# A change to a kernel

A Trainium2 kernel in Tile for eight cores. Each change is traced through the code before it is run; then its result is given, and at the end why.

## The inputs

From the reference program:

~~~python
D_MODEL = 1024
BATCH = 1
SEQ = 1024
DEPTH = 2
N_HEADS = D_MODEL // 128
QK_NOPE_DIM = 64
QK_ROPE_DIM = 32
QK_HEAD_DIM = QK_NOPE_DIM + QK_ROPE_DIM
V_HEAD_DIM = 64
ATTN_WIDTH = N_HEADS * V_HEAD_DIM
Q_LORA_RANK = D_MODEL // 4
KV_LORA_RANK = D_MODEL // 4
ROPE_THETA = 10000.0
Q_BLOCK = 128
FOURIER_WIDTH = D_MODEL // 2
FOURIER_GROUP_DIM = 128
N_FOURIER_GROUPS = FOURIER_WIDTH // FOURIER_GROUP_DIM
N_BRANCHES = 2
NORM_EPS = 1e-6
IN_WIDTH = (Q_LORA_RANK + KV_LORA_RANK + QK_ROPE_DIM + ATTN_WIDTH
            + 2 * FOURIER_WIDTH + N_BRANCHES * D_MODEL)
kernel_name = "hybrid_mla_fourier_gated_encoder"
_drawn_inputs = setup_float32
def setup_float32(seed: int = 0) -> dict:
    key = jax.random.key(0)
    ks = jax.random.split(key, 14)
    L, D = DEPTH, D_MODEL
    def nrm(k, shape, fan_in):
        return jax.random.normal(k, shape, jnp.float32) * fan_in ** -0.5
    def gain(k, shape):
        return 1.0 + 0.05 * jax.random.normal(k, shape, jnp.float32)
    return {
        "x": jax.random.normal(ks[0], (BATCH, SEQ, D), jnp.float32),
        "norm_g": gain(ks[1], (L, D)),
        "w_in": nrm(ks[2], (L, D, IN_WIDTH), D),
        "q_latent_g": gain(ks[3], (L, Q_LORA_RANK)),
        "kv_latent_g": gain(ks[4], (L, KV_LORA_RANK)),
        "w_uq": nrm(ks[5], (L, Q_LORA_RANK, N_HEADS * QK_HEAD_DIM), Q_LORA_RANK),
        "w_ukv": nrm(ks[6], (L, KV_LORA_RANK, N_HEADS * (QK_NOPE_DIM + V_HEAD_DIM)), KV_LORA_RANK),
        "q_head_g": gain(ks[7], (L, QK_HEAD_DIM)),
        "k_head_g": gain(ks[8], (L, QK_HEAD_DIM)),
        "w_attn_proj": nrm(ks[9], (L, ATTN_WIDTH, D), ATTN_WIDTH),
        "w_fourier_proj": nrm(ks[10], (L, FOURIER_WIDTH, D), FOURIER_WIDTH),
        "b_merge": 0.1 * jax.random.normal(ks[11], (L, N_BRANCHES, D), jnp.float32),
        "w_out": nrm(ks[12], (L, D, D), D) * (2 * DEPTH) ** -0.5,
    }
def setup_float32(seed=0):
    import zlib
    import numpy as np
    out = dict(_drawn_inputs(seed))
    spreads = {}
    factors = {'norm_g': 4.523,
     'q_latent_g': 8.0,
     'kv_latent_g': 8.0,
     'w_uq': 3.629,
     'w_ukv': 3.277,
     'q_head_g': 8.0,
     'k_head_g': 8.0,
     'w_attn_proj': 3.274,
     'b_merge': 8.0}
    for name, (base, spread) in spreads.items():
        noise = np.random.default_rng([zlib.crc32(name.encode()), seed]).standard_normal(out[name].shape)
        drawn = base * np.exp(spread * noise) if base else spread * noise
        out[name] = __import__('jax').numpy.asarray(drawn.astype(out[name].dtype))
    for name, factor in factors.items():
        out[name] = (out[name] * factor).astype(out[name].dtype)
    return out
def setup_inputs():
    return {k: jnp.asarray(v).astype(jnp.bfloat16) for k, v in setup_float32(0).items()}
~~~

## The kernel

This version passes the check below. Parts that the changes do not touch are left out, as marked.

~~~python
from collections import deque
import numpy as np
from concourse import mybir
import concourse.bass as bass
BF = mybir.dt.bfloat16
F32 = mybir.dt.float32
F16 = mybir.dt.float16
FR = mybir.dt.float32r
AF = mybir.ActivationFunctionType
OP = mybir.AluOpType
AX = mybir.AxisListType
GROUPS = [list(range(8))]
EPS = 1e-6
QK_SCALE = 96.0 ** -0.5
def input_shard_spec():
    return {}
def _tables():
    n = np.arange(128)
    t1 = np.zeros((128, 8, 16, 2))
    for r in range(8):
        k2 = r + 8 * np.arange(16)
        a = 2 * np.pi * np.outer(n, k2) / 128
# ... lines 23 to 48 left out
def kernel(tc, ins, outs):
# ... lines 50 to 55 left out
    ACT, DVE, POOL, PE = nc.scalar, nc.vector, nc.gpsimd, nc.tensor
# ... lines 57 to 63 left out
    ):
        def psW(name, shape=(128, 512), dt=F32):
            return pp.tile(list(shape), dt, name=name, tag="W", bufs=2)
        def psS(name, shape=(128, 512), dt=F32):
            return pp.tile(list(shape), dt, name=name, tag="S", bufs=2)
        def psT(name, shape=(128, 512), dt=F32):
            return pp.tile(list(shape), dt, name=name, tag="T", bufs=2)
        def psO(name, shape=(128, 512), dt=F32):
            return pp.tile(list(shape), dt, name=name, tag="O", bufs=1)
        def psM(name, shape=(128, 512), dt=F32):
            return pp.tile(list(shape), dt, name=name, tag="M", bufs=1)
        ACT.preload_act_table_set("natural_log_exp_and_others")
        xrow = cst.tile([128, 1024], BF, name="xrow")
# ... lines 77 to 80 left out
        e32 = cst.tile([128, 128], F32, name="e32")
        ACT.dma_start(out=e32[:], in_=e32_d[:, :])
        vec = cst.tile([48, 128], BF, name="vec")
        ACT.dma_start(out=vec[0:16, :], in_=ins["norm_g"].rearrange("l (k p) -> (l k) p", p=128))
        ACT.dma_start(out=vec[16:48, :], in_=ins["b_merge"].rearrange("l b (k p) -> (l b k) p", p=128))
        vec2 = cst.tile([4, 96], BF, name="vec2")
        ACT.dma_start(out=vec2[0:2, :], in_=ins["q_head_g"][:, :])
        ACT.dma_start(out=vec2[2:4, :], in_=ins["k_head_g"][:, :])
        vec3 = cst.tile([4, 256], BF, name="vec3")
        ACT.dma_start(out=vec3[0:2, :], in_=ins["q_latent_g"][:, :])
        ACT.dma_start(out=vec3[2:4, :], in_=ins["kv_latent_g"][:, :])
        W = [{}, {}]
        gated = {}
        def gate(key, inst):
            info = mybir.DependencyInfo(mybir.DependencyClass.Sync, mybir.DependencyReason.DATA)
            for d in gated.pop(key, []):
                tc.add_manual_dep(d.ins, inst.ins.name, info, reason="weights after the exchange")
        def load_lat(l):
            w = W[l]["lat"] = wp.tile([128, 8, 544], BF, name="w_lat")
            src = ins["w_in"][l].rearrange("(k p) c -> p k c", p=128)
            for i in range(8):
                nc.sync.dma_start(out=w[:, i, :], in_=src[:, i, 0:544])
        def load_up(l):
            w = W[l]["ukv"] = wp.tile([128, 2, 1024], BF, name="w_ukv")
            src = ins["w_ukv"][l].rearrange("(k p) c -> p k c", p=128)
            for i in range(2):
                nc.sync.dma_start(out=w[:, i, :], in_=src[:, i, :])
            w = W[l]["uq"] = wp.tile([128, 2, 768], BF, name="w_uq")
            src = ins["w_uq"][l].rearrange("(k p) c -> p k c", p=128)
            for i in range(2):
                nc.sync.dma_start(out=w[:, i, :], in_=src[:, i, :])
        items = [(l, nm) for l in range(2) for nm in ("u", "zf", "za", "g0", "g1", "g2", "g3", "fp", "ap", "o0", "o1")]
        ring = {"next": 0, "free": 8}
        COL0 = {"u": 1056, "zf": 1568, "za": 544, "g0": 3104, "g1": 3616, "g2": 2080, "g3": 2592, "o0": 0, "o1": 512}
        HELD = {(0, "g1"): 0, (0, "g2"): 0, (0, "g3"): 0, (0, "fp"): 0, (1, "ap"): 1, (1, "o0"): 1, (1, "o1"): 1}
        def load_ring(l, nm):
            held = gated.setdefault(HELD[(l, nm)], []) if (l, nm) in HELD else []
            if nm in ("fp", "ap"):
                w = wgp.tile([128, 4, 1024], BF, name="w_" + nm, tag="g")
# ... lines 120 to 123 left out
            else:
                w = wgp.tile([128, 8, 512], BF, name="w_" + nm, tag="g")
# ... lines 126 to 129 left out
            W[l][nm] = w
        def refill(done=0):
            ring["free"] += done
            while ring["next"] < len(items) and ring["free"] > 0:
                if items[ring["next"]] == (1, "u"):
                    load_lat(1)
                    load_up(1)
                load_ring(*items[ring["next"]])
                ring["next"] += 1
                ring["free"] -= 1
        load_lat(0)
        load_up(0)
        ctw = cst.tile([128, 192], F32, name="ctw")
# ... lines 143 to 145 left out
        t16 = cst.tile([128, 768], F16, name="t16")
# ... lines 147 to 151 left out
        idb = cst.tile([128, 128], BF, name="idb")
        DVE.tensor_copy(idb[:], e32[:])
        idr = cst.tile([128, 128], FR, name="idr")
        DVE.tensor_copy(idr[:], e32[:])
        id2r = cst.tile([128, 128], FR, name="id2r")
        DVE.tensor_scalar_mul(id2r[:], e32[:], 2.0)
        negi = cst.tile([128, 128], BF, name="negi")
        DVE.tensor_scalar_mul(negi[:], e32[:], -1.0)
        onesb = cst.tile([128, 2], BF, name="onesb")
        DVE.memset(onesb[:], 1.0)
        ones16 = cst.tile([128, 128], F16, name="ones16")
        POOL.memset(ones16[:], 1.0)
        epst = cst.tile([128, 1], F32, name="epst")
        POOL.memset(epst[:], EPS)
        nmp = cst.tile([128, 8, 128], BF, name="nmp")
        POOL.memset(nmp[:], 0.0)
        va = cst.tile([128, 8, 66], F16, name="va")
        POOL.memset(va[:, :, 64:66], 2.0)
        idh = cst.tile([128, 128], F16, name="idh")
        DVE.tensor_copy(idh[:], e32[:])
        recvK = cst.tile([128, 8, 128], FR, name="recvK")
        recvQ = [cst.tile([128, 8, 64], FR, name="recvQ%d" % h) for h in range(2)]
        recvO = [cst.tile([64, 8, 64], F16, name="recvO%d" % h) for h in range(2)]
        recvFV = cst.tile([128, 8, 16, 12], F16, name="recvFV")
        DVE.tensor_copy(recvK[96:97, :, :], ones16[96:97, :].unsqueeze(1).broadcast_to([1, 8, 128]))
        warm = cst.tile([128, 512], BF, name="warm")
# ... lines 178 to 183 left out
        vT = cst.tile([128, 48], F32, name="vT")
        DVE.tensor_copy(vT[:], vT_ps[:, 0:48])
        hb = cst.tile([128, 32], F32, name="hb")
        DVE.tensor_scalar_mul(hb[:], vT[:, 16:48], 0.5)
        xT = sb.tile([128, 8, 128], F32, name="xT", bufs=2)
# ... lines 189 to 193 left out
        def keep_warm():
            PE.matmul(psT("wm_ps")[:, :], warm[:, 0:128], warm[:], start=True, stop=True)
        filler = deque()
        posts = deque()
        def fill(n=1):
            for _ in range(n):
                late = list(posts)
                posts.clear()
                if filler:
                    filler.popleft()()
                for f in late:
                    f()
        tabs = []
        gl = cst.tile([128, 2, 512], BF, name="gl")
        gh = cst.tile([128, 4, 32], BF, name="gh")
        def latent_gain(l, eng):
            g_ps = psW("gl_ps")
            for i in range(2):
                PE.matmul(g_ps[:, 256 * i:256 * i + 256], idb[0:4, 2 * i + l:2 * i + l + 1].broadcast_to([4, 128]), vec3[:, :], start=True, stop=True)
            eng(gl[:, l, :], g_ps[:, :])
        def head_tables():
            h_ps = psT("h_ps", (128, 1024), BF)
            PE.transpose(h_ps[0:96, 0:4], vec2[:, :], idb[0:4, 0:4])
            hg = cst.tile([96, 4], F32, name="hg")
            DVE.tensor_copy(hg[:], h_ps[0:96, 0:4])
            gqk = cst.tile([96, 2], F32, name="gqk")
# ... lines 220 to 225 left out
            for l in range(2):
                tq = cst.tile([128, 64], F32, name="tq_%d" % l)
                tk = cst.tile([128, 64], F32, name="tk_%d" % l)
# ... lines 229 to 232 left out
        with tc.manual_schedule(engines={mybir.EngineType.PE, mybir.EngineType.Activation, mybir.EngineType.DVE}):
            for l in range(2):
                w = W[l]
                gT = vT[:, 8 * l:8 * l + 8]
                hi = sb.tile([128, 8, 128], BF, name="hi")
                lo = sb.tile([128, 8, 128], BF, name="lo")
                sq = sb.tile([128, 8, 128], BF, name="sq")
                lat = psO("lat")
                kp = psM("kp")
                st = sb.tile([128, 16], F32, name="st", bufs=2)
                dg = sb.tile([128, 128], F16, name="dg")
                def row_stats():
                    ms = psW("ms")
                    for k in range(8):
                        PE.matmul(ms[:, 0:2], sq[:, k, :], onesb[:], start=k == 0, stop=k == 7)
                    ACT.activation(st[:, 0:1], ms[:, 0:1], AF.Ln, scale=1.0 / 1024, bias=epst[:])
                    ACT.activation(st[:, 1:2], st[:, 0:1], AF.Exp, scale=-0.5)
                    DVE.tensor_scalar(st[:, 2:3], ms[:, 0:1], EPS / 1024, EPS * EPS, op0=OP.mult, op1=OP.add)
                    DVE.tensor_scalar_mul(dg[:], e32[:], st[:, 1:2])
                def lat_mm(k):
                    for part, src in enumerate((hi, lo)):
                        st, sp = part == 0 and k == 0, part == 1 and k == 7
                        PE.matmul(lat[:, :], src[:, k, :], w["lat"][:, k, 0:512], start=st, stop=sp)
                        PE.matmul(kp[:, 0:32], src[:, k, :], w["lat"][:, k, 512:544], start=st, stop=sp)
                def scale_x(k, src):
                    ACT.activation(hi[:, k, :], src, AF.Copy, scale=gT[:, k:k + 1])
                    DVE.scalar_tensor_tensor(lo[:, k, :], src, gT[:, k:k + 1], hi[:, k, :], op0=OP.mult, op1=OP.subtract)
# ... lines 260 to 272 left out
                else:
                    xn = sb.tile([128, 8, 128], F32, name="xT", bufs=2)
                    for k in range(8 + 2):
                        if k < 8:
                            if k % 4 == 0:
                                x_ps2 = psS("x_ps2")
                            c = k % 4
                            for i in range(8):
                                PE.matmul(x_ps2[:, 128 * c:128 * c + 128], W[0]["o%d" % (k // 4)][:, i, 128 * c:128 * c + 128], mT[:, i, :], start=i == 0, stop=i == 7)
                            if c == 3:
                                refill(1)
                            DVE.scalar_tensor_tensor(xn[:, k, :], x_ps2[:, 128 * c:128 * c + 128], 0.5, xT[:, k, :], op0=OP.mult, op1=OP.add)
                            scale_x(k, xn[:, k, :])
                            POOL.tensor_tensor(sq[:, k, :], xn[:, k, :], xn[:, k, :], op=OP.mult)
                            if k == 7:
                                ACT.preload_act_table_set("natural_log_exp_and_others")
                        if k >= 2:
                            if k == 9:
                                row_stats()
                            lat_mm(k - 2)
                    xT = xn
                gqk, tq, tk = tabs[l]
                xg = sb.tile([128, 4, 128], F32, name="xg")
# ... lines 296 to 300 left out
                rb = sb.tile([128, 128], F32, name="rb")
                ACT.copy(rb[:], rb_ps[:, 0:128])
                cg = sb.tile([128, 512], F32, name="cg")
                chi = sb.tile([128, 512], BF, name="chi")
                clo = sb.tile([128, 512], BF, name="clo")
                scr = sb.tile([128, 768], F32, name="scr")
                KV, QL = slice(256, 512), slice(0, 256)
# ... lines 308 to 312 left out
                hn = sb.tile([128, 8, 128], F16, name="hn")
# ... lines 314 to 316 left out
                cT = sb.tile([128, 8, 128], BF, name="cT")
# ... lines 318 to 325 left out
                kpe = sb.tile([128, 32], F32, name="kpe")
# ... lines 327 to 330 left out
                sqp = sb.tile([128, 32], F32, name="sqp")
# ... lines 332 to 334 left out
                for i in range(4):
                    PE.matmul(k_ps[:, :], cT[:, i, :], ukv[:, i % 2, :, 0:64], start=i == 0, stop=i == 3)
                q_ps = [psS("q_ps0"), psS("q_ps1")]
                for b in range(2):
                    for i in range(4):
                        PE.matmul(q_ps[b][:, 0:384], cT[:, 4 + i, :], w["uq"][:, i % 2, 384 * b:384 * b + 384], start=i == 0, stop=i == 3)
                v_ps = psT("v_ps")
                for i in range(4):
                    PE.matmul(v_ps[:, :], cT[:, i, :], ukv[:, i % 2, :, 64:128], start=i == 0, stop=i == 3)
                for k in range(4):
                    DVE.scalar_tensor_tensor(hn[:, k, :], xT[:, k, :], gT[:, k:k + 1], rb[:], op0=OP.mult, op1=OP.mult)
                POOL.tensor_scalar(st[:, 9:10], st[:, 4:5], 1.0 / 256, st[:, 2:3], op0=OP.mult, op1=OP.add)
                POOL.tensor_scalar_mul(st[:, 9:10], st[:, 9:10], EPS)
                kA = sb.tile([128, 32], F32, name="kA")
                kB = sb.tile([128, 32], F32, name="kB")
                POOL.tensor_tensor(kA[:], kpe[:], tk[:, 0:32], op=OP.mult)
                POOL.tensor_tensor(kB[:], kpe[:], tk[:, 32:64], op=OP.mult)
                POOL.tensor_tensor(kA[:, 0:16], kA[:, 0:16], kB[:, 16:32], op=OP.subtract)
                POOL.tensor_tensor(kA[:, 16:32], kA[:, 16:32], kB[:, 0:16], op=OP.add)
                ssh = sb.tile([128, 48], F32, name="ssh", bufs=2)
                sqk = sb.tile([128, 512], F32, name="sqk")
                qA = sb.tile([128, 8, 32], F32, name="qA")
                qB = sb.tile([128, 8, 32], F32, name="qB")
                qp = sb.tile([128, 8, 32], F32, name="qp")
                kn = sb.tile([128, 8, 96], FR, name="kn")
                qn = sb.tile([128, 8, 96], FR, name="qn")
                rk, rq, rkk = ssh[:, 24:32], ssh[:, 32:40], ssh[:, 40:48]
                qh_ = [q_ps[b][:, 0:384].rearrange("p (h c) -> p h c", c=96) for b in range(2)]
                def q_square(b):
                    ACT.activation(scr[:, 384 * b:384 * b + 384], q_ps[b][:, 0:384], AF.Square)
                    ACT.copy(qp[:, 4 * b:4 * b + 4, :], qh_[b][:, :, 64:96])
                    DVE.reduce_sum(ssh[:, 8 + 4 * b:12 + 4 * b], scr[:, 384 * b:384 * b + 384].rearrange("p (h c) -> p h c", c=96), axis=AX.X)
                    hs = slice(4 * b, 4 * b + 4)
                    POOL.tensor_tensor(qA[:, hs, :], qp[:, hs, :], tq[:, 0:32].unsqueeze(1).broadcast_to([128, 4, 32]), op=OP.mult)
                    POOL.tensor_tensor(qB[:, hs, :], qp[:, hs, :], tq[:, 32:64].unsqueeze(1).broadcast_to([128, 4, 32]), op=OP.mult)
                    POOL.tensor_tensor(qA[:, hs, 0:16], qA[:, hs, 0:16], qB[:, hs, 16:32], op=OP.subtract)
                    POOL.tensor_tensor(qA[:, hs, 16:32], qA[:, hs, 16:32], qB[:, hs, 0:16], op=OP.add)
                def q_rs(b):
                    c = slice(4 * b, 4 * b + 4)
                    ACT.activation(ssh[:, 16 + 4 * b:20 + 4 * b], ssh[:, 8 + 4 * b:12 + 4 * b], AF.Ln, scale=1.0 / 96, bias=st[:, 9:10])
                    ACT.activation(ssh[:, 32 + 4 * b:36 + 4 * b], ssh[:, 16 + 4 * b:20 + 4 * b], AF.Exp, scale=-0.5)
                def q_norm(b):
                    hs = slice(4 * b, 4 * b + 4)
                    DVE.tensor_tensor(qn[:, hs, 0:64], qh_[b][:, :, 0:64], rq[:, hs].unsqueeze(2).broadcast_to([128, 4, 64]), op=OP.mult)
                    DVE.tensor_tensor(qn[:, hs, 64:96], qA[:, hs, :], rq[:, hs].unsqueeze(2).broadcast_to([128, 4, 32]), op=OP.mult)
                ACT.activation(sqk[:], k_ps[:, :], AF.Square)
                DVE.reduce_sum(ssh[:, 0:8], sqk[:].rearrange("p (h c) -> p h c", c=64), axis=AX.X)
                DVE.tensor_scalar(ssh[:, 0:8], ssh[:, 0:8], st[:, 7:8], st[:, 8:9], op0=OP.mult, op1=OP.add)
                q_square(0)
                ACT.activation(ssh[:, 16:24], ssh[:, 0:8], AF.Ln, scale=1.0 / 96, bias=epst[:])
                ACT.activation(rk, ssh[:, 16:24], AF.Exp, scale=-0.5)
                DVE.tensor_scalar_mul(rkk, rk, st[:, 6:7])
                for b in range(2):
                    hs = slice(4 * b, 4 * b + 4)
                    DVE.tensor_tensor(
                        kn[:, hs, 0:64], k_ps[:, 256 * b:256 * b + 256].rearrange("p (h c) -> p h c", c=64),
                        rkk[:, hs].unsqueeze(2).broadcast_to([128, 4, 64]), op=OP.mult)
                    DVE.tensor_tensor(
                        kn[:, hs, 64:96], kA[:].unsqueeze(1).broadcast_to([128, 4, 32]),
                        rk[:, hs].unsqueeze(2).broadcast_to([128, 4, 32]), op=OP.mult)
                q_square(1)
                q_rs(0)
# ... lines 397 to 399 left out
                sendFV = sb.tile([128, 8, 16, 12], F16, name="sendFV")
                sendK = sb.tile([128, 8, 128], FR, name="sendK")
                sendQ = sb.tile([128, 2, 8, 64], FR, name="sendQ")
                us = sb.tile([128, 512], F16, name="us")
                u_ps = psW("u_ps")
                def u_mm(k0, k1):
                    for k in range(k0, k1):
                        PE.matmul(u_ps[:, :], hn[:, k, :], w["u"][:, k, :], start=k == 0, stop=k == 7)
                def head_T(src, b):
                    t_ps = psT("t_ps", (128, 4, 128), FR)
                    for i in range(4):
                        PE.transpose(t_ps[0:96, i, :], src[:, 4 * b + i, :], idr[:])
                    return t_ps[0:96, :, :].bitcast(F32)
                def four1(b):
                    a_ps = psW("a_ps")
                    for i in range(2):
                        PE.matmul(a_ps[:, 256 * i:256 * i + 256], us[:, 128 * (2 * b + i):128 * (2 * b + i) + 128], T1, start=True, stop=True)
                    ACT.copy(
                        sendFV[:, :, :, 4 * b:4 * b + 4].rearrange("p r c (j i) -> p j r c i", j=2),
                        a_ps[:, :].rearrange("p (j r c i) -> p j r c i", j=2, r=8, i=2))
                ACT.activation(sendFV[:, :, :, 8:12], v_ps[:, :].rearrange("p (h c i) -> p h c i", c=16, i=4), AF.Copy, scale=st[:, 6:7])
                u_mm(0, 2)
                t_ = head_T(kn, 0)
                ACT.copy(sendK[0:96, 0:4, :], t_)
                u_mm(2, 5)
                t_ = head_T(kn, 1)
                DVE.tensor_copy(sendK[0:96, 4:8, :], t_)
                with tc.collective(replica_groups=GROUPS, shared_outs=[recvK[:]], sems=1, stream="k") as cc:
                    (rv,) = cc.sems
                    inc = cc.remote_dma_broadcast_einops(recvK[0:96], sendK[0:96], remote_sem=rv, rearrange="R p S f -> S p R f")
                    cc.wait_inc(rv, inc, acquire=[recvK[0:96]])
                u_mm(5, 8)
                sq_out = [sendQ[0:96, :, 4 * b:4 * b + 4, :].rearrange("p t h r -> p h t r") for b in range(2)]
                t_ = head_T(qn, 0)
                ACT.activation(sq_out[0], t_.rearrange("p h (t r) -> p h t r", t=2), AF.Copy, scale=gqk[:, l:l + 1])
                ACT.copy(us[:], u_ps[:, :])
                t_ = head_T(qn, 1)
                DVE.tensor_scalar_mul(sq_out[1], t_.rearrange("p h (t r) -> p h t r", t=2), gqk[:, l:l + 1])
                for h in range(2):
                    with tc.collective(replica_groups=GROUPS, shared_outs=[recvQ[h][:]], sems=1, stream="q%d" % h) as cc:
                        (rv,) = cc.sems
                        inc = cc.remote_dma_broadcast_einops(recvQ[h][0:96], sendQ[0:96, h], remote_sem=rv, rearrange="R p S f -> S p R f")
                        cc.wait_inc(rv, inc, acquire=[recvQ[h][0:96]])
                four1(0)
                four1(1)
                with tc.collective(replica_groups=GROUPS, shared_outs=[recvFV[:]], sems=1, stream="fv") as cc:
                    (rv,) = cc.sems
                    inc = cc.remote_dma_broadcast_einops(
                        recvFV[:].rearrange("p s c i -> p s (c i)"), sendFV[:].rearrange("p s c i -> p s (c i)"),
                        remote_sem=rv, rearrange="R p S f -> S p R f")
                    cc.wait_inc(rv, inc, acquire=[recvFV[:]])
                refill(1)
                zs = {nm: sb.tile([128, 4, 128], F16, name="zs_" + nm) for nm in ("zf", "za")}
                tg = [sb.tile([128, 512], F16, name="tg%d" % j) for j in range(4)]
                mf = sb.tile([128, 2, 512], F16, name="mf")
                fz = sb.tile([128, 4, 128], F16, name="fz")
                gs = sb.tile([128, 4, 256], F16, name="gs")
                cur = {}
                def z_unit(nm, c, l=l, w=w, hn=hn, zs=zs, cur=cur):
                    if c == 0:
                        cur["z"] = psW("z_ps")
                    z_ps = cur["z"]
                    for k in range(8):
                        PE.matmul(z_ps[:, 128 * c:128 * c + 128], w[nm][:, k, 128 * c:128 * c + 128], hn[:, k, :], start=k == 0, stop=k == 7)
                    if c == 3:
                        refill(1)
                        tz = sb.tile([128, 512], F16, name="tz", bufs=2)
                        th = ACT.activation(tz[:], z_ps[:, :], AF.Tanh, scale=0.5)
                        if nm == "zf":
                            gate(l, th)
                        posts.append(lambda: DVE.scalar_tensor_tensor(zs[nm][:].rearrange("p c r -> p (c r)"), tz[:], 1.0, z_ps[:, :], op0=OP.add, op1=OP.mult))
                def g_unit(j, c, l=l, w=w, hn=hn, tg=tg, cur=cur):
                    if c % 2 == 0:
                        cur["g"] = psW("gp")
                    gp = cur["g"]
                    for k in range(8):
                        PE.matmul(gp[:, 128 * (c % 2):128 * (c % 2) + 128], w["g%d" % j][:, k, 128 * c:128 * c + 128], hn[:, k, :], start=k == 0, stop=k == 7)
                    if c % 2 == 1:
                        for i in range(2):
                            bi = 16 * l + (8, 12, 0, 4)[j] + c - 1 + i
                            ACT.activation(tg[j][:, 128 * (c - 1 + i):128 * (c + i)], gp[:, 128 * i:128 * i + 128], AF.Tanh, scale=0.5, bias=hb[:, bi:bi + 1])
                    if c == 3:
                        refill(1)
                def f2_unit(b, gs=gs):
                    g_ps = psW("g_ps")
                    for i in range(2):
                        for ri, tab in ((0, T2re), (1, T2im)):
                            PE.matmul(g_ps[:, 256 * i:256 * i + 256], recvFV[:].rearrange("p s c i -> p (s c) i")[:, :, 2 * (2 * b + i) + ri], tab,
                                      start=ri == 0, stop=ri == 1)
                    posts.append(lambda: DVE.tensor_copy(gs[:, 2 * b:2 * b + 2, :], g_ps[:, :].rearrange("p (g c) -> p g c", g=2)))
                def f3_unit(gs=gs, fz=fz, zs=zs):
                    f_ps = psW("f_ps")
                    for g_ in range(4):
                        for ri in range(2):
                            PE.matmul(f_ps[:, 128 * g_:128 * g_ + 128], gs[:, g_, 128 * ri:128 * ri + 128], tw[:, 128 * ri:128 * ri + 128], start=ri == 0, stop=ri == 1)
                    posts.append(lambda: DVE.tensor_tensor(fz[:].rearrange("p c r -> p (c r)"), f_ps[:, :], zs["zf"][:].rearrange("p c r -> p (c r)"), op=OP.mult))
                def y_unit(j, c2, w=w, fz=fz, tg=tg, mf=mf, cur=cur):
                    if c2 == 0:
                        cur["y"] = psW("yf_ps")
                    y_ps = cur["y"]
                    for c in (2 * c2, 2 * c2 + 1):
                        for k in range(4):
                            PE.matmul(y_ps[:, 128 * c:128 * c + 128], w["fp"][:, k, 512 * j + 128 * c:512 * j + 128 * c + 128], fz[:, k, :], start=k == 0, stop=k == 3)
                    if c2 == 1:
                        if j == 1:
                            refill(1)
                        posts.append(lambda: DVE.scalar_tensor_tensor(mf[:, j, :], tg[j][:], 1.0, y_ps[:, :], op0=OP.add, op1=OP.mult))
                for nm in ("zf", "za"):
                    for c in range(4):
                        filler.append(lambda nm=nm, c=c, f=z_unit: f(nm, c))
                for j in range(2):
                    for c in range(4):
                        filler.append(lambda j=j, c=c, f=g_unit: f(j, c))
                for b in range(2):
                    filler.append(lambda b=b, f=f2_unit: f(b))
                for c in range(4):
                    filler.append(lambda j=2, c=c, f=g_unit: f(j, c))
                filler.append(f3_unit)
                for c in range(4):
                    filler.append(lambda j=3, c=c, f=g_unit: f(j, c))
                for j in range(2):
                    for c2 in range(2):
                        filler.append(lambda j=j, c=c2, f=y_unit: f(j, c))
                fill(7)
                POOL.tensor_copy(va[:, :, 0:64].rearrange("p s (c i) -> p s c i", i=4), recvFV[:, :, :, 8:12])
                mx = sb.tile([128, 8, 2], F32, name="mx", bufs=2)
                sendO = sb.tile([64, 2, 8, 64], F16, name="sendO")
                def pass1(t, hf):
                    s_ps = psS("s_ps")
                    q_t = recvQ[t // 4][0:96, 2 * (t % 4):2 * (t % 4) + 2, :]
                    PE.matmul(s_ps[:, :], q_t, recvK[0:96, 4 * hf:4 * hf + 4, :], start=True, stop=True)
                    DVE.reduce_max(mx[:, t, hf:hf + 1], s_ps[:, :], axis=AX.X)
                def rowmax(qd):
                    ts_ = slice(2 * qd, 2 * qd + 2)
                    DVE.tensor_reduce(nmp[:, ts_, 96:97], mx[:, ts_, :], axis=AX.X, op=OP.max)
                def maxrow(qd):
                    m_ps = psM("m_ps")
                    for i in range(2):
                        PE.matmul(m_ps[:, 128 * i:128 * i + 128], nmp[:, 2 * qd + i, :], negi[:], start=True, stop=True)
                    c0 = 4 * (qd % 2)
                    ACT.copy(recvQ[qd // 2][96:97, c0:c0 + 4, :], m_ps[96:97, 0:256].rearrange("p (t r) -> p t r", t=4))
                pts, o_tiles = {}, {}
                def scores(n):
                    qd, p = n // 4, n % 4
                    c0 = 4 * (qd % 2)
                    st_ps = psT("st_ps")
                    for i in range(2):
                        PE.matmul(st_ps[:, 256 * i:256 * i + 256], recvK[0:97, 2 * p + i, :], recvQ[qd // 2][0:97, c0:c0 + 4, :], start=True, stop=True)
                    pts[n] = ptp.tile([128, 512], F16, name="pt")
                    ACT.activation(pts[n][:], st_ps[:, :], AF.Exp, scale=QK_SCALE)
                def pv(n):
                    qd, p = n // 4, n % 4
                    if p == 0:
                        o_tiles[qd] = psO("o_ps")
                    o_ps = o_tiles[qd]
                    for i in range(2):
                        kt = 2 * p + i
                        for t in range(2):
                            PE.matmul(
                                o_ps[:, 128 * t:128 * t + 66], pts[n][:, 256 * i + 128 * t:256 * i + 128 * t + 128], va[:, kt, :],
                                start=kt == 0 and t == 0, stop=kt == 7, skip_group_check=True)
                    if p == 3:
                        ov = o_ps[:, 0:256].rearrange("p (t c) -> p t c", t=2)
                        rec = sb.tile([128, 2], F32, name="rec", bufs=2)
                        DVE.reciprocal(rec[:], ov[:, :, 64])
                        on = sb.tile([128, 2, 64], F16, name="on", bufs=2)
                        DVE.tensor_tensor(on[:], ov[:, :, 0:64], rec[:].unsqueeze(2).broadcast_to([128, 2, 64]), op=OP.mult)
                        o_tiles[qd] = on
                def out_T(qd):
                    oT_ps = psM("oT_ps", (64, 256), F16)
                    for t in range(2):
                        PE.transpose(oT_ps[:, 128 * t:128 * t + 128], o_tiles[qd][:, t, :], idh[:])
                    c0 = 4 * (qd % 2)
                    DVE.tensor_copy(sendO[:, qd // 2, c0:c0 + 4, :], oT_ps[:, :].rearrange("p (t r) -> p t r", t=4))
                    if qd % 2 == 1:
                        h = qd // 2
                        with tc.collective(replica_groups=GROUPS, shared_outs=[recvO[h][:]], sems=1, stream="o%d" % h) as cc:
                            (rv,) = cc.sems
                            inc = cc.remote_dma_broadcast_einops(recvO[h][:], sendO[:, h], remote_sem=rv, rearrange="R p S f -> S p R f")
                            cc.wait_inc(rv, inc, acquire=[recvO[h][:]])
                for n in range(4):
                    pass1(n // 2, n % 2)
# ... lines 582 to 585 left out
                maxrow(0)
                pass1(2, 1)
                fill(2)
                for n in range(18):
                    if n < 16:
                        scores(n)
                    if n < 10:
                        pass1((n + 6) // 2, n % 2)
                        if n % 4 == 1:
                            rowmax(1 + n // 4)
                    if n % 2 == 0 and len(filler) > 4:
                        fill(2)
                    if n >= 2:
                        pv(n - 2)
                    if n % 4 == 2 and n < 12:
                        maxrow(1 + n // 4)
                    if n % 4 == 2 and n >= 6:
                        out_T(n // 4 - 1)
                out_T(3)
                fill(1)
                if l == 0:
                    latent_gain(1, ACT.copy)
                if l == 1:
                    xr = sb.tile([128, 8, 128], FR, name="xr", tag="sendK")
                    POOL.tensor_copy(xr[:], xT[:])
                    f_out = []
                    for j in range(2):
                        f_out.append(psT("f_out"))
                        for c in range(4):
                            PE.matmul(f_out[j][:, 128 * c:128 * c + 128], xr[:, 4 * j + c, :], id2r[:], start=c == 0, stop=False, skip_group_check=True)
                fill(len(filler) + 1)
                oz = sb.tile([128, 4, 128], F16, name="oz")
                for h in range(2):
                    ro = recvO[h][:].rearrange("p (a b) r -> p a b r", b=2)
                    for b in range(2):
                        DVE.tensor_tensor(oz[64 * b:64 * b + 64, :, 64 * h:64 * h + 64], ro[:, :, b, :], zs["za"][64 * b:64 * b + 64, :, 64 * h:64 * h + 64], op=OP.mult)
                mT = sb.tile([128, 8, 128], F16, name="mT")
                for j in range(2):
                    y_ps = psS("ya_ps")
                    for c in range(4):
                        for k in range(4):
                            PE.matmul(y_ps[:, 128 * c:128 * c + 128], w["ap"][:, k, 512 * j + 128 * c:512 * j + 128 * c + 128], oz[:, k, :], start=k == 0, stop=k == 3)
                    if j == 1:
                        refill(1)
                    ma = sb.tile([128, 512], F16, name="ma", bufs=2)
                    for c2 in range(2):
                        s_ = slice(256 * c2, 256 * c2 + 256)
                        DVE.scalar_tensor_tensor(ma[:, s_], tg[2 + j][:, s_], 1.0, y_ps[:, s_], op0=OP.add, op1=OP.mult)
                        DVE.tensor_tensor(
                            mT[:, 4 * j + 2 * c2:4 * j + 2 * c2 + 2, :].rearrange("p c r -> p (c r)"), ma[:, s_], mf[:, j, s_], op=OP.add)
                if l == 1:
                    for j in range(2):
                        for k in range(8):
                            PE.matmul(f_out[j][:, :], mT[:, k, :], w["o%d" % j][:, k, :], start=False, stop=k == 7, skip_group_check=True)
                        so = sb.tile([128, 512], BF, name="so", bufs=2)
                        ACT.activation(so[:], f_out[j][:, :], AF.Copy, scale=0.5)
                        ga = wgp.tile([128, 8, 512], BF, name="ga", tag="g")
                        with tc.collective(replica_groups=GROUPS, shared_outs=[ga[:]], sems=1, stream="f%d" % j) as cc:
                            (rv,) = cc.sems
                            inc = cc.remote_dma_broadcast_einops(ga[:], so[:], remote_sem=rv, repeat="R p f -> S p R f")
                            cc.wait_inc(rv, inc, acquire=[ga[:]])
                        nc.sync.dma_start(
                            out=outs[0][0].rearrange("(r e) d -> r e d", e=8)[:, :, 512 * j:512 * j + 512], in_=ga[:])
~~~

## The check

Each version is built for the chip and then run in the instruction-level simulator with its race detector on. The run must end, and the outputs must be finite and agree with the reference within bounds. A version can fail by a data race, a semaphore race, a deadlock, NaN or inf, wrong values, a read of memory that it has not written, or a refusal by the build. The simulator fills memory that was never written with NaN and refuses most reads of bytes that still belong to an earlier tile. Tile gives a tile its slot at its first write; tiles of one tag take their slots in the order in which the code first writes them, while other ready work may be reordered; a deadlock over slots is found when the kernel is built.

## Change 1, to the kernel above

~~~diff
--- before.py
+++ after.py
@@ -109,7 +109,7 @@
             src = ins["w_uq"][l].rearrange("(k p) c -> p k c", p=128)
             for i in range(2):
                 nc.sync.dma_start(out=w[:, i, :], in_=src[:, i, :])
-        items = [(l, nm) for l in range(2) for nm in ("u", "zf", "za", "g0", "g1", "g2", "g3", "fp", "ap", "o0", "o1")]
+        items = [(l, nm) for l in range(2) for nm in ("u", "zf", "za", "g0", "g1", "g2", "fp", "g3", "ap", "o0", "o1")]
         ring = {"next": 0, "free": 8}
         COL0 = {"u": 1056, "zf": 1568, "za": 544, "g0": 3104, "g1": 3616, "g2": 2080, "g3": 2592, "o0": 0, "o1": 512}
         HELD = {(0, "g1"): 0, (0, "g2"): 0, (0, "g3"): 0, (0, "fp"): 0, (1, "ap"): 1, (1, "o0"): 1, (1, "o1"): 1}
@@ -274,18 +274,15 @@
                     xn = sb.tile([128, 8, 128], F32, name="xT", bufs=2)
                     for k in range(8 + 2):
                         if k < 8:
-                            if k % 4 == 0:
-                                x_ps2 = psS("x_ps2")
+                            x_ps2 = psS("x_ps2")
                             c = k % 4
                             for i in range(8):
-                                PE.matmul(x_ps2[:, 128 * c:128 * c + 128], W[0]["o%d" % (k // 4)][:, i, 128 * c:128 * c + 128], mT[:, i, :], start=i == 0, stop=i == 7)
+                                PE.matmul(x_ps2[:, 0:128], W[0]["o%d" % (k // 4)][:, i, 128 * c:128 * c + 128], mT[:, i, :], start=i == 0, stop=i == 7)
                             if c == 3:
                                 refill(1)
-                            DVE.scalar_tensor_tensor(xn[:, k, :], x_ps2[:, 128 * c:128 * c + 128], 0.5, xT[:, k, :], op0=OP.mult, op1=OP.add)
+                            DVE.scalar_tensor_tensor(xn[:, k, :], x_ps2[:, 0:128], 0.5, xT[:, k, :], op0=OP.mult, op1=OP.add)
                             scale_x(k, xn[:, k, :])
                             POOL.tensor_tensor(sq[:, k, :], xn[:, k, :], xn[:, k, :], op=OP.mult)
-                            if k == 7:
-                                ACT.preload_act_table_set("natural_log_exp_and_others")
                         if k >= 2:
                             if k == 9:
                                 row_stats()
@@ -338,7 +335,7 @@
                 for b in range(2):
                     for i in range(4):
                         PE.matmul(q_ps[b][:, 0:384], cT[:, 4 + i, :], w["uq"][:, i % 2, 384 * b:384 * b + 384], start=i == 0, stop=i == 3)
-                v_ps = psT("v_ps")
+                v_ps = psO("v_ps")
                 for i in range(4):
                     PE.matmul(v_ps[:, :], cT[:, i, :], ukv[:, i % 2, :, 64:128], start=i == 0, stop=i == 3)
                 for k in range(4):
@@ -356,8 +353,8 @@
                 qA = sb.tile([128, 8, 32], F32, name="qA")
                 qB = sb.tile([128, 8, 32], F32, name="qB")
                 qp = sb.tile([128, 8, 32], F32, name="qp")
-                kn = sb.tile([128, 8, 96], FR, name="kn")
-                qn = sb.tile([128, 8, 96], FR, name="qn")
+                kn = [sb.tile([128, 4, 96], FR, name="kn%d" % b) for b in range(2)]
+                qn = [sb.tile([128, 4, 96], FR, name="qn%d" % b) for b in range(2)]
                 rk, rq, rkk = ssh[:, 24:32], ssh[:, 32:40], ssh[:, 40:48]
                 qh_ = [q_ps[b][:, 0:384].rearrange("p (h c) -> p h c", c=96) for b in range(2)]
                 def q_square(b):
@@ -375,8 +372,8 @@
                     ACT.activation(ssh[:, 32 + 4 * b:36 + 4 * b], ssh[:, 16 + 4 * b:20 + 4 * b], AF.Exp, scale=-0.5)
                 def q_norm(b):
                     hs = slice(4 * b, 4 * b + 4)
-                    DVE.tensor_tensor(qn[:, hs, 0:64], qh_[b][:, :, 0:64], rq[:, hs].unsqueeze(2).broadcast_to([128, 4, 64]), op=OP.mult)
-                    DVE.tensor_tensor(qn[:, hs, 64:96], qA[:, hs, :], rq[:, hs].unsqueeze(2).broadcast_to([128, 4, 32]), op=OP.mult)
+                    DVE.tensor_tensor(qn[b][:, :, 0:64], qh_[b][:, :, 0:64], rq[:, hs].unsqueeze(2).broadcast_to([128, 4, 64]), op=OP.mult)
+                    DVE.tensor_tensor(qn[b][:, :, 64:96], qA[:, hs, :], rq[:, hs].unsqueeze(2).broadcast_to([128, 4, 32]), op=OP.mult)
                 ACT.activation(sqk[:], k_ps[:, :], AF.Square)
                 DVE.reduce_sum(ssh[:, 0:8], sqk[:].rearrange("p (h c) -> p h c", c=64), axis=AX.X)
                 DVE.tensor_scalar(ssh[:, 0:8], ssh[:, 0:8], st[:, 7:8], st[:, 8:9], op0=OP.mult, op1=OP.add)
@@ -387,10 +384,10 @@
                 for b in range(2):
                     hs = slice(4 * b, 4 * b + 4)
                     DVE.tensor_tensor(
-                        kn[:, hs, 0:64], k_ps[:, 256 * b:256 * b + 256].rearrange("p (h c) -> p h c", c=64),
+                        kn[b][:, :, 0:64], k_ps[:, 256 * b:256 * b + 256].rearrange("p (h c) -> p h c", c=64),
                         rkk[:, hs].unsqueeze(2).broadcast_to([128, 4, 64]), op=OP.mult)
                     DVE.tensor_tensor(
-                        kn[:, hs, 64:96], kA[:].unsqueeze(1).broadcast_to([128, 4, 32]),
+                        kn[b][:, :, 64:96], kA[:].unsqueeze(1).broadcast_to([128, 4, 32]),
                         rk[:, hs].unsqueeze(2).broadcast_to([128, 4, 32]), op=OP.mult)
                 q_square(1)
                 q_rs(0)
@@ -405,10 +402,16 @@
                 def u_mm(k0, k1):
                     for k in range(k0, k1):
                         PE.matmul(u_ps[:, :], hn[:, k, :], w["u"][:, k, :], start=k == 0, stop=k == 7)
+                def zf_unit(c):
+                    if c == 0:
+                        zf_ps.append(psM("zf_ps"))
+                    for k in range(8):
+                        PE.matmul(zf_ps[0][:, 128 * c:128 * c + 128], w["zf"][:, k, 128 * c:128 * c + 128], hn[:, k, :], start=k == 0, stop=k == 7)
+                zf_ps = []
                 def head_T(src, b):
                     t_ps = psT("t_ps", (128, 4, 128), FR)
                     for i in range(4):
-                        PE.transpose(t_ps[0:96, i, :], src[:, 4 * b + i, :], idr[:])
+                        PE.transpose(t_ps[0:96, i, :], src[b][:, i, :], idr[:])
                     return t_ps[0:96, :, :].bitcast(F32)
                 def four1(b):
                     a_ps = psW("a_ps")
@@ -417,22 +420,23 @@
                     ACT.copy(
                         sendFV[:, :, :, 4 * b:4 * b + 4].rearrange("p r c (j i) -> p j r c i", j=2),
                         a_ps[:, :].rearrange("p (j r c i) -> p j r c i", j=2, r=8, i=2))
-                ACT.activation(sendFV[:, :, :, 8:12], v_ps[:, :].rearrange("p (h c i) -> p h c i", c=16, i=4), AF.Copy, scale=st[:, 6:7])
+                zf_unit(0)
                 u_mm(0, 2)
                 t_ = head_T(kn, 0)
                 ACT.copy(sendK[0:96, 0:4, :], t_)
-                u_mm(2, 5)
+                zf_unit(1)
                 t_ = head_T(kn, 1)
                 DVE.tensor_copy(sendK[0:96, 4:8, :], t_)
                 with tc.collective(replica_groups=GROUPS, shared_outs=[recvK[:]], sems=1, stream="k") as cc:
                     (rv,) = cc.sems
                     inc = cc.remote_dma_broadcast_einops(recvK[0:96], sendK[0:96], remote_sem=rv, rearrange="R p S f -> S p R f")
                     cc.wait_inc(rv, inc, acquire=[recvK[0:96]])
-                u_mm(5, 8)
+                u_mm(2, 8)
                 sq_out = [sendQ[0:96, :, 4 * b:4 * b + 4, :].rearrange("p t h r -> p h t r") for b in range(2)]
                 t_ = head_T(qn, 0)
                 ACT.activation(sq_out[0], t_.rearrange("p h (t r) -> p h t r", t=2), AF.Copy, scale=gqk[:, l:l + 1])
                 ACT.copy(us[:], u_ps[:, :])
+                zf_unit(2)
                 t_ = head_T(qn, 1)
                 DVE.tensor_scalar_mul(sq_out[1], t_.rearrange("p h (t r) -> p h t r", t=2), gqk[:, l:l + 1])
                 for h in range(2):
@@ -440,6 +444,8 @@
                         (rv,) = cc.sems
                         inc = cc.remote_dma_broadcast_einops(recvQ[h][0:96], sendQ[0:96, h], remote_sem=rv, rearrange="R p S f -> S p R f")
                         cc.wait_inc(rv, inc, acquire=[recvQ[h][0:96]])
+                zf_unit(3)
+                ACT.activation(sendFV[:, :, :, 8:12], v_ps[:, :].rearrange("p (h c i) -> p h c i", c=16, i=4), AF.Copy, scale=st[:, 6:7])
                 four1(0)
                 four1(1)
                 with tc.collective(replica_groups=GROUPS, shared_outs=[recvFV[:]], sems=1, stream="fv") as cc:
@@ -464,9 +470,7 @@
                     if c == 3:
                         refill(1)
                         tz = sb.tile([128, 512], F16, name="tz", bufs=2)
-                        th = ACT.activation(tz[:], z_ps[:, :], AF.Tanh, scale=0.5)
-                        if nm == "zf":
-                            gate(l, th)
+                        ACT.activation(tz[:], z_ps[:, :], AF.Tanh, scale=0.5)
                         posts.append(lambda: DVE.scalar_tensor_tensor(zs[nm][:].rearrange("p c r -> p (c r)"), tz[:], 1.0, z_ps[:, :], op0=OP.add, op1=OP.mult))
                 def g_unit(j, c, l=l, w=w, hn=hn, tg=tg, cur=cur):
                     if c % 2 == 0:
@@ -504,9 +508,12 @@
                         if j == 1:
                             refill(1)
                         posts.append(lambda: DVE.scalar_tensor_tensor(mf[:, j, :], tg[j][:], 1.0, y_ps[:, :], op0=OP.add, op1=OP.mult))
-                for nm in ("zf", "za"):
-                    for c in range(4):
-                        filler.append(lambda nm=nm, c=c, f=z_unit: f(nm, c))
+                tz = sb.tile([128, 512], F16, name="tz", bufs=2)
+                gate(l, ACT.activation(tz[:], zf_ps[0][:, :], AF.Tanh, scale=0.5))
+                DVE.scalar_tensor_tensor(zs["zf"][:].rearrange("p c r -> p (c r)"), tz[:], 1.0, zf_ps[0][:, :], op0=OP.add, op1=OP.mult)
+                refill(1)
+                for c in range(4):
+                    filler.append(lambda c=c, f=z_unit: f("za", c))
                 for j in range(2):
                     for c in range(4):
                         filler.append(lambda j=j, c=c, f=g_unit: f(j, c))
@@ -515,12 +522,12 @@
                 for c in range(4):
                     filler.append(lambda j=2, c=c, f=g_unit: f(j, c))
                 filler.append(f3_unit)
-                for c in range(4):
-                    filler.append(lambda j=3, c=c, f=g_unit: f(j, c))
                 for j in range(2):
                     for c2 in range(2):
                         filler.append(lambda j=j, c=c2, f=y_unit: f(j, c))
-                fill(7)
+                for c in range(4):
+                    filler.append(lambda j=3, c=c, f=g_unit: f(j, c))
+                fill(3)
                 POOL.tensor_copy(va[:, :, 0:64].rearrange("p s (c i) -> p s c i", i=4), recvFV[:, :, :, 8:12])
                 mx = sb.tile([128, 8, 2], F32, name="mx", bufs=2)
                 sendO = sb.tile([64, 2, 8, 64], F16, name="sendO")
@@ -586,14 +593,13 @@
                 maxrow(0)
                 pass1(2, 1)
                 fill(2)
-                for n in range(18):
-                    if n < 16:
-                        scores(n)
+                for n in range(16):
+                    scores(n)
                     if n < 10:
                         pass1((n + 6) // 2, n % 2)
                         if n % 4 == 1:
                             rowmax(1 + n // 4)
-                    if n % 2 == 0 and len(filler) > 4:
+                    if n % 2 == 0 and len(filler) > 6:
                         fill(2)
                     if n >= 2:
                         pv(n - 2)
@@ -601,48 +607,53 @@
                         maxrow(1 + n // 4)
                     if n % 4 == 2 and n >= 6:
                         out_T(n // 4 - 1)
+                pv(14)
+                fill(1)
+                pv(15)
+                fill(1)
                 out_T(3)
-                fill(1)
                 if l == 0:
                     latent_gain(1, ACT.copy)
                 if l == 1:
                     xr = sb.tile([128, 8, 128], FR, name="xr", tag="sendK")
                     POOL.tensor_copy(xr[:], xT[:])
                     f_out = []
-                    for j in range(2):
-                        f_out.append(psT("f_out"))
-                        for c in range(4):
-                            PE.matmul(f_out[j][:, 128 * c:128 * c + 128], xr[:, 4 * j + c, :], id2r[:], start=c == 0, stop=False, skip_group_check=True)
+                    for p in range(4):
+                        f_out.append((psT if p < 2 else psS)("f_out"))
+                        for c in range(2):
+                            PE.matmul(f_out[p][:, 128 * c:128 * c + 128], xr[:, 2 * p + c, :], id2r[:], start=c == 0, stop=False, skip_group_check=True)
                 fill(len(filler) + 1)
+                if l == 0:
+                    ACT.preload_act_table_set("natural_log_exp_and_others")
                 oz = sb.tile([128, 4, 128], F16, name="oz")
                 for h in range(2):
                     ro = recvO[h][:].rearrange("p (a b) r -> p a b r", b=2)
                     for b in range(2):
                         DVE.tensor_tensor(oz[64 * b:64 * b + 64, :, 64 * h:64 * h + 64], ro[:, :, b, :], zs["za"][64 * b:64 * b + 64, :, 64 * h:64 * h + 64], op=OP.mult)
                 mT = sb.tile([128, 8, 128], F16, name="mT")
-                for j in range(2):
-                    y_ps = psS("ya_ps")
-                    for c in range(4):
+                for p in range(4):
+                    j, c2 = p // 2, p % 2
+                    y_ps = psW("ya_ps")
+                    for c in range(2):
                         for k in range(4):
-                            PE.matmul(y_ps[:, 128 * c:128 * c + 128], w["ap"][:, k, 512 * j + 128 * c:512 * j + 128 * c + 128], oz[:, k, :], start=k == 0, stop=k == 3)
-                    if j == 1:
+                            PE.matmul(y_ps[:, 128 * c:128 * c + 128], w["ap"][:, k, 256 * p + 128 * c:256 * p + 128 * c + 128], oz[:, k, :], start=k == 0, stop=k == 3)
+                    if p == 3:
                         refill(1)
-                    ma = sb.tile([128, 512], F16, name="ma", bufs=2)
-                    for c2 in range(2):
-                        s_ = slice(256 * c2, 256 * c2 + 256)
-                        DVE.scalar_tensor_tensor(ma[:, s_], tg[2 + j][:, s_], 1.0, y_ps[:, s_], op0=OP.add, op1=OP.mult)
-                        DVE.tensor_tensor(
-                            mT[:, 4 * j + 2 * c2:4 * j + 2 * c2 + 2, :].rearrange("p c r -> p (c r)"), ma[:, s_], mf[:, j, s_], op=OP.add)
+                    ma = sb.tile([128, 256], F16, name="ma", bufs=2)
+                    s_ = slice(256 * c2, 256 * c2 + 256)
+                    DVE.scalar_tensor_tensor(ma[:], tg[2 + j][:, s_], 1.0, y_ps[:, 0:256], op0=OP.add, op1=OP.mult)
+                    DVE.tensor_tensor(mT[:, 2 * p:2 * p + 2, :].rearrange("p c r -> p (c r)"), ma[:], mf[:, j, s_], op=OP.add)
                 if l == 1:
-                    for j in range(2):
+                    for p in range(4):
+                        j, c2 = p // 2, p % 2
                         for k in range(8):
-                            PE.matmul(f_out[j][:, :], mT[:, k, :], w["o%d" % j][:, k, :], start=False, stop=k == 7, skip_group_check=True)
-                        so = sb.tile([128, 512], BF, name="so", bufs=2)
-                        ACT.activation(so[:], f_out[j][:, :], AF.Copy, scale=0.5)
-                        ga = wgp.tile([128, 8, 512], BF, name="ga", tag="g")
-                        with tc.collective(replica_groups=GROUPS, shared_outs=[ga[:]], sems=1, stream="f%d" % j) as cc:
+                            PE.matmul(f_out[p][:, 0:256], mT[:, k, :], w["o%d" % j][:, k, 256 * c2:256 * c2 + 256], start=False, stop=k == 7, skip_group_check=True)
+                        so = sb.tile([128, 256], BF, name="so", bufs=2)
+                        ACT.activation(so[:], f_out[p][:, 0:256], AF.Copy, scale=0.5)
+                        ga = wgp.tile([128, 8, 256], BF, name="ga", tag="g")
+                        with tc.collective(replica_groups=GROUPS, shared_outs=[ga[:]], sems=1, stream="f%d" % p) as cc:
                             (rv,) = cc.sems
                             inc = cc.remote_dma_broadcast_einops(ga[:], so[:], remote_sem=rv, repeat="R p f -> S p R f")
                             cc.wait_inc(rv, inc, acquire=[ga[:]])
                         nc.sync.dma_start(
-                            out=outs[0][0].rearrange("(r e) d -> r e d", e=8)[:, :, 512 * j:512 * j + 512], in_=ga[:])
+                            out=outs[0][0].rearrange("(r e) d -> r e d", e=8)[:, :, 256 * p:256 * p + 256], in_=ga[:])
~~~

### Trace

1. The diff, hunk by hunk.
 - `items`: "fp" moves before "g3" (tag "g", 8 slots).
 - Layer-1 residual: one S bank per k, columns 0:128; the table preload leaves.
 - `v_ps`: tag T to tag O (bufs=1).
 - `kn`, `qn`: two [128, 4, 96] FR tiles each.
 - `zf_unit`: new, tag M (bufs=1), interleaved with `u_mm` and `head_T`; the `v_ps` evacuation into `sendFV` moves later.
 - `z_unit` loses the gate; the zf tanh, gate, product and `refill(1)` become inline code.
 - Filler order: zf units go, and the y units move between `f3_unit` and the g3 units; `fill(7)` becomes `fill(3)`.
 - The score loop has 16 trips, with the tail `pv`/`fill` calls written out.
 - Tail: four f_out banks (2 T, 2 S), `ya_ps` in W, four 256-wide collectives "f0" to "f3".

2. Ring. Initially 8 items load: u, zf, za, g0, g1, g2, fp, g3. The refills then follow consumption: u brings ap, zf brings o0, za brings o1, g0 brings layer-1 u, and so on; fp is now consumed (y) before g3, which matches the list. The gate in layer 0 pops the list holding g1, g2, fp and g3, all loaded earlier. In layer 1, u's refill loads item 19, "ap", before `gate(1, ...)`, while o0 loads after it, because `refill(1)` now follows the gate. Could an ungated load be wrong? `gate` only adds dependencies; without it o0 still has its slot and data dependencies. It is a timing matter. `load_ring` is partly left out.

3. Residual. For k = 0, 3, 7 the matmuls write `x_ps2[:, 0:128]` with `start=i == 0`, and DVE reads the same columns. Two S slots alternate, and each is reused after its one reader. The weight is indexed by k // 4 and c, so o0 covers k = 0..3 and o1 covers 4..7. The preload now sits after the filler in layer 0; the Trainium skill says the back end places a table load before any activation that needs one, so the values do not hang on the hint.

4. `v_ps` in O. The earlier O tile is `lat`. Does a reader of `lat` come after `v_ps`'s first write? The lines that build `cT` from it are left out, but `v_ps` is a product of `cT`, and the printed code after it never names `lat`. The last reader of `v_ps` is the activation into `sendFV[:, :, :, 8:12]`, ahead of `psO("o_ps")` in `pv(0)`. One slot suffices on these lines.

5. `kn`/`qn`. The writers fill `kn[b][:, :, 0:64]` and `64:96`, and `qn[b]` likewise; `head_T` reads `src[b][:, i, :]` for i = 0..3. All 96 columns of the four heads are covered. The `q_norm` calls are in left-out lines, but its signature is unchanged.

6. `zf_unit`. `zf_ps = []` is bound before the first call `zf_unit(0)`. The four units write columns 0:128 to 384:512 of one M bank, each with `start` on its own first k. A start clears the bits of the whole bank, on the 32-partition quadrants that its output touches (here all four), but not the data, and each column group is finished before the next begins, so earlier sums stay. `u_ps` is a W bank, so the interleaving cannot clear its bits. The tanh and the product read `zf_ps[0]` before `psM("m_ps")` is first written, so M's one slot is released. `zs["zf"]` is now written inline, well before `f3_unit`'s product.

7. Filler order. The new queue has 27 entries: za 0–3, g0 4–7, g1 8–11, f2 12–13, g2 14–17, `f3_unit` 18, y 19–22, g3 23–26. Which products reach their consumer through `posts`? `fill` runs:
 `late = list(posts)`, `posts.clear()`, then `filler.popleft()()`, then `for f in late: f()`.
 A post made by one unit is thus emitted after the next unit, not before it.
 - f2 with b = 1 (entry 13) posts the copy to `gs`; it is emitted after entry 14, and `f3_unit` is entry 18. That gap is enough.
 - `f3_unit` posts `DVE.tensor_tensor(fz[:]..., f_ps[:, :], zs["zf"]...)`. The next popped entry is 19, `y_unit(0, 0)`, which immediately issues matmuls whose moving operand is `fz[:, k, :]`, k = 0..3. Only after it returns does `late` emit the write of `fz`.

8. Can anything flush the post in between? `posts` is emptied only inside `fill`, on the printed lines. Counting without the left-out lines 582–585: 27 − 3 − 2 = 22; the even trips take two each while more than 6 remain, so n = 0 leaves 20, n = 10 leaves 10, n = 12 pops entries 17 and 18 and leaves 8. At n = 14 the first pop is entry 19. A fill in the left-out lines, which precede the loop, would shift the trip but not the order of entries 18 and 19. Before the change four g3 units stood between them, so the `fz` write came after the first of these and ahead of y.

9. Consequence. In layer 0 `fz` is a new tile from `sb.tile([128, 4, 128], F16, name="fz")`, and its only writer is that post. `y_unit(0, 0)`, c = 0 and 1, reads all four k blocks before that write exists in program order. Tile derives its dependencies from the order of accesses, so the later write is ordered after the read, not the reverse; PE and DVE are under `manual_schedule`, so PE keeps this order too. The tile has not had its first write and hence no slot at that read. `y_unit(0, 1)` onward would see the written values.

10. Remaining places. The y post for `mf[:, 1, :]` and the last tanh of g3 are emitted by the tail fills before `mT`. The f_out tiles use T and S, while the remaining units and `ya_ps` use only W, so no slot is needed twice. `start=c == 0` clears each f_out bank once; c = 1 then overwrites clear columns, and the 256-wide accumulation adds to both. Indices 2p, 256p and `s_` agree with the former 4j + 2c2 blocks. Each `ga` takes a "g" slot released by layer-1 weights consumed earlier.

11. Weighing. One fault stands, certain on every schedule: the first y unit reads `fz` before its only write is issued. Nothing printed orders the write earlier. It would be met first as a read of a never-written tile; NaN in the output would be its downstream form, and a build refusal over the missing slot is a lesser alternative. The forecast is a failure by reading unwritten memory.

Verdict before the run: it reads memory that it has not written, or goes out of bounds (chance of passing: 4 in 100).

### Result

The version read memory that it had not written, or went out of bounds.

~~~text
concourse.bass_interp.WorkerFailure: Worker process crashed during simulation: 1 (exit code 1), 2 (exit code 1), 3 (exit code 1), 4 (exit code 1), 5 (exit code 1), 6 (exit code 1), 7 (exit code 1), 8 (exit code 1)
Worker 1 raised RuntimeError: Attempt to read data for sbuf tensor fz_625 (id: 90) accessed memory that's uninitialized
(The other workers' errors are in this exception's `raised`, and on stderr.)
~~~

## Trying a fix

Steps 7 to 9 found this fault. The message's `fz_625` is the `fz` tile; 625 and id 90 are its labels. Workers 1 to 8 crashed, and only worker 1's error is printed. The repair must issue the `fz` write before `y_unit(0, 0)`, so `f3_unit` makes it directly.

~~~diff
--- before.py
+++ after.py
@@ -497,5 +497,5 @@
                         for ri in range(2):
                             PE.matmul(f_ps[:, 128 * g_:128 * g_ + 128], gs[:, g_, 128 * ri:128 * ri + 128], tw[:, 128 * ri:128 * ri + 128], start=ri == 0, stop=ri == 1)
-                    posts.append(lambda: DVE.tensor_tensor(fz[:].rearrange("p c r -> p (c r)"), f_ps[:, :], zs["zf"][:].rearrange("p c r -> p (c r)"), op=OP.mult))
+                    DVE.tensor_tensor(fz[:].rearrange("p c r -> p (c r)"), f_ps[:, :], zs["zf"][:].rearrange("p c r -> p (c r)"), op=OP.mult)
                 def y_unit(j, c2, w=w, fz=fz, tg=tg, mf=mf, cur=cur):
                     if c2 == 0:
~~~

The `fz` write now precedes every y unit, so Tile makes their matmuls wait for it. `zs["zf"]` and `gs` are both written earlier, and `f_ps` gives up its W slot sooner, so the two W slots still suffice, `gl_ps` included. The delayed `gs`, `za` and `mf` products have a unit or a flush before their readers. The remaining risk is a second fault in the tail or layer 1, which the crash would have hidden. Chance of passing: 88 in 100.

The patched version passed the check.

The run bears out the cause and the forecast; the patched version was not run on a chip. The patch cures the fault: the product now precedes its first reader in program order. All of the change stays. Given up is the product's one-unit deferral. Two g3 units queued before the y units would also part them (not run).

## Why change 1 failed

The rule comes from the code of `fill`: a post is emitted after the next filler unit, so a producer that posts its result needs another unit, or a `fill` call that finds the queue empty and so only flushes `posts`, between itself and its first reader. A dependency that Tile derives from the order of accesses cannot run from a write that comes later in the program. Before the change the g3 units stood in that place.

A chip would compute wrong values: the first y unit's matmuls would multiply whatever `fz`'s bytes held, and the result enters `mf[:, 0, 0:256]` (not run).

The trace in hindsight. The forecast of the failure was right. Steps 7 and 8 decided it, and both hold. The recount agrees: 27 entries, and entry 19 is popped right after entry 18.

Step 9's "no slot at that read" and step 11's build refusal were inferences; the build went through, and the simulator met the read on a named tensor.

Steps 2, 4 and 5 leaned partly on left-out lines (`load_ring`, the readers of `lat`, the `q_norm` calls). The patched version keeps those parts unchanged, so the check accepts them there.

To carry over. When units move in a queue whose results are written by deferred callbacks, find where each callback is emitted relative to the next unit, and check that another unit or a flush of the callbacks stands between the producer and its first consumer, or issue the write directly.
